# Two-layer backbone with Fourier mixing, gated convolution and routed expert layers

A Trainium2 kernel in raw Bass, and a series of changes to it. Each change is traced through the code, then its result is given.

The kernel is one program per engine inside a `nc.Block()`, with semaphores as the only ordering between engines and buffers placed by hand in one arena, many of them overlapping in different phases. Layer 0 mixes the sequence by folded Fourier tables and layer 1 by a gated convolution; each then runs a top-2 router over 16 experts. In `residual`, VectorE scales a PSUM product into `XS[m % 2]` and adds it to `X`; in `hidden` it forms the normalised rows `H`, which are stored to `h_dram` and transposed on TensorE for the router. Token rows are gathered by index into `XG`, transposed into `XT`, and multiplied by the gate, up and down weights of the expert of each slot. `link` makes VectorE wait for its own instruction through `dve_step`, and counts such as `h_ready`, `x_ready` and `y_mm` carry tiles between engines.

## The inputs

The reference program's inputs, by name, type and shape:

~~~text
x: float32 [1, 1024, 1024]
c: float32 [1, 1024]
ctx: float32 [1, 256, 1024]
c_ctx: float32 [1024]
w_ada: float32 [2, 1024, 6144]
b_ada: float32 [2, 6144]
norm_mix: float32 [2, 1024]
norm_ffn: float32 [2, 1024]
fourier_w_out: float32 [1, 1024, 1024]
conv_w_in: float32 [1, 1024, 3072]
conv_w: float32 [1, 3, 1024]
conv_w_out: float32 [1, 1024, 1024]
mla_w_in: float32 [0, 1024, 448]
mla_q_norm: float32 [0, 256]
mla_kv_norm: float32 [0, 128]
mla_w_uq: float32 [0, 256, 3072]
mla_w_ukv: float32 [0, 128, 4096]
mla_q_gain: float32 [0, 192]
mla_k_gain: float32 [0, 192]
mla_w_out: float32 [0, 2048, 1024]
gqa_w_in: float32 [0, 1024, 1536]
gqa_q_gain: float32 [0, 64]
gqa_k_gain: float32 [0, 64]
gqa_sink: float32 [0, 16]
gqa_w_out: float32 [0, 1024, 1024]
router_w: float32 [1024, 16]
router_bias: float32 [16]
moe_w_gate: float32 [2, 16, 1024, 256]
moe_w_up: float32 [2, 16, 1024, 256]
moe_w_down: float32 [2, 16, 256, 1024]
~~~

## The kernel

This version passes the check below. Parts that the changes do not touch are left out, as marked.

~~~python
import numpy as np
from contextlib import ExitStack
import concourse.bass as bass
from concourse import mybir
P = 128
SEQ, D = 1024, 1024
NT = SEQ // P
NC = D // P
BANK = 512
GROUPS, GROUP = 4, 256
EXPERTS, EGROUPS, PER_GROUP, TOP = 16, 4, 4, 2
FF = 256
PAIRS = SEQ * TOP
MAX_SLOTS = (PAIRS + EXPERTS * (P - 1)) // P
ADA = 6 * D
ADA_BLOCK = 256
N_ADA = ADA // ADA_BLOCK
EPS = 1e-6
TILES = [(1, 2), (257, 2), (513, 2), (769, 2), (2, 4), (514, 4), (4, 8), (0, 8)]
N_FOLD = 384
N_FREQ = 640
N_TABLE = 4 * 512 + 2 * 256 + 256 + 256 + 6 * P
def dft_tables():
    n = np.arange(512)[:, None]
    def pos(rows, k):
        a = 2 * np.pi * ((n[:rows] * k[None, :]) % SEQ) / SEQ
        t = np.concatenate([np.cos(a), np.sin(a)], 1) / np.sqrt(SEQ * GROUP)
        return t.reshape(rows // P, P, -1).transpose(1, 0, 2).reshape(P, -1)
    j = np.arange(256)
    parts = [pos(512, 2 * j + 1), pos(256, 4 * j[:128] + 2), pos(128, 8 * j[:128] + 4), pos(128, 8 * j[:128])]
    d = np.arange(P)[:, None]
    for parity in range(2):
        a = 2 * np.pi * ((d * (2 * j[None, :128] + parity)) % GROUP) / GROUP
        parts += [np.cos(a), np.sin(a), -np.sin(a)]
    return np.concatenate(parts, 1).astype(np.float32)
C_IDENT, C_ONES, C_LOWER, C_ROW = 0, 128, 256, 384
C_PRIO, C_TRI, C_STEP, C_TOKEN, C_SLOT = 512, 516, 772, 780, 788
N_CONST = 788 + 40
def shape_constants():
# ... lines 40 to 50 left out
    t[:, C_SLOT:C_SLOT + 40] = np.arange(40)
    return t
def backbone(nc, x, c, w_ada, b_ada, norm_mix, norm_ffn, fourier_w_out, conv_w_in, conv_w, conv_w_out,
             router_w, router_bias, moe_w_gate, moe_w_up, moe_w_down, tables, constants, out):
    f32, f32r, i32, u32 = mybir.dt.float32, mybir.dt.float32r, mybir.dt.int32, mybir.dt.uint32
    ALU, ACT, X_AXIS = mybir.AluOpType, mybir.ActivationFunctionType, mybir.AxisListType.X
    top = ExitStack()
    ds = bass.ds
    def sem(name):
        return top.enter_context(nc.semaphore(name))
    def width(shape):
        n = 4
        for k in shape[1:]:
            n *= k
        return n
    class Region:
        def __init__(self, start):
            self.at = start
        def put(self, name, shape, dt=f32):
            t = nc.alloc_sbuf_tensor_at(name, shape, dt, offset=self.at)
            self.at += (width(shape) + 31) // 32 * 32
            return t
    x_rows, out_rows = x[0], out[0]
    arena = top.enter_context(nc.sbuf_tensor("arena", [P, (nc.sbuf_bytes_remaining - 1024) // 4], f32))
    base = (nc.sbuf_base - width(arena.shape) + 31) // 32 * 32
    keep = Region(base)
    X = keep.put("X", [P, NT, D])
    XS = [keep.put(f"XS{i}", [P, D]) for i in range(2)]
    ROWS = keep.put("ROWS", [P, 4, D])
    G1, GS2, SH2, G2 = (ROWS[:, i, :] for i in range(4))
    K = keep.put("K", [P, N_CONST])
    ident, ones, lower = (K[:, a:a + P] for a in (C_IDENT, C_ONES, C_LOWER))
    RW = keep.put("RW", [P, NC, EXPERTS])
    RB = keep.put("RB", [P, EXPERTS])
    CW = keep.put("CW", [P, 3, NC])
    CC = keep.put("CC", [P, NC])
    SC = keep.put("SC", [P, NC])
    NM = keep.put("NM", [P, 2, NC])
    AC = keep.put("AC", [P, 3, NC])
    SHS = keep.put("SHS", [P, 2, GROUPS])
    SS, VAR, SD, RS, RT = (keep.put(n, [P, NT]) for n in ("SS", "VAR", "SD", "RS", "RT"))
    TOKI = keep.put("TOKI", [P, MAX_SLOTS], u32)
    WOF = keep.put("WOF", [P, MAX_SLOTS])
    SEID = keep.put("SEID", [P, MAX_SLOTS + 1], i32)
    POSI = keep.put("POSI", [P, TOP, NT], u32)
    SQ = keep.put("SQ", [P, D])
    ada_at = keep.at
    ACC = keep.put("ACC", [P, ADA])
    WA = [keep.put(f"WA{i}", [P, NC, ADA_BLOCK]) for i in range(2)]
    fourier_at = keep.at
    phase = keep.at
    PT = Region(base).put("PT", [P, NC, 2, N_FREQ])
    r = Region(base + width(PT.shape))
    FAB = r.put("FAB", [P, 2, D])
    FAA = r.put("FAA", [P, 2, D])
    r = Region(fourier_at)
    XN = r.put("XN", [P, NT, D])
    fold_at = r.at
    FB = r.put("FB", [P, 4, D])
    fa_at = r.at
    FA = r.put("FA", [P, 4, D])
    tables_at = r.at
    TB = r.put("TB", [P, N_TABLE])
    ef_at = r.at
    EF = [r.put(f"EF{i}", [P, 2, 2, N_FREQ]) for i in range(2)]
    assert r.at <= base + width(arena.shape) - 32, (r.at - base, width(arena.shape))
    r = Region(fa_at)
    FAAB = r.put("FAAB", [P, D])
    FAAA = r.put("FAAA", [P, D])
    WAE = Region(ef_at).put("WAE", [P, 2, NC, ADA_BLOCK])
    FT = Region(fourier_at).put("FT", [P, NC, SEQ])
    WF = Region(fold_at).put("WF", [P, NC, D])
    VS = Region(ada_at - width(SQ.shape)).put("VS", [P, 2, N_FOLD])
    ST = Region(ada_at - width(SQ.shape)).put("ST", [EXPERTS, SEQ])
    r = Region(phase)
    WGU = [r.put(f"WGU{i}", [P, NC, 2 * FF]) for i in range(2)]
    WD = [r.put(f"WD{i}", [P, FF // P, D]) for i in range(2)]
    XG = [r.put(f"XG{i}", [P, D]) for i in range(2)]
    XT = [r.put(f"XT{i}", [P, NC, P]) for i in range(2)]
    YO = [r.put(f"YO{i}", [P, D]) for i in range(2)]
    HE = [r.put(f"HE{i}", [P, FF]) for i in range(2)]
    HET = [r.put(f"HET{i}", [P, FF // P, P]) for i in range(2)]
    SG = r.put("SG", [P, FF])
    NF0 = Region(tables_at).put("NF0", [P, D])
    r = Region(ada_at)
    H = [r.put(f"H{i}", [P, D]) for i in range(4)]
    HTM = [r.put(f"HTM{i}", [P, NC, P]) for i in range(2)]
    r = Region(phase)
    SMALL = r.put("SMALL", [P, 24, NT, EXPERTS])
    TINY = r.put("TINY", [P, 24, 40])
    ROWHOT = r.put("ROWHOT", [P, TOP * NT, P])
    SLOTHOT = r.put("SLOTHOT", [P, TOP * NT, 2, MAX_SLOTS])
    assert r.at <= base + width(arena.shape) - 32, (r.at - base, width(arena.shape))
    CG = [Region(phase + 4096 * i).put(f"CG{i}", [P, D]) for i in range(8)]
    r = Region(phase)
    HTH = r.put("HTH", [P, NC, SEQ], f32r)
    HTL = r.put("HTL", [P, NC, SEQ], f32r)
    zt_at = r.at
    ZT = r.put("ZT", [P, NC, SEQ])
    u_at = r.at
    U = r.put("U", [P, SEQ + 2])
    assert r.at <= base + width(arena.shape) - 32, (r.at - base, width(arena.shape))
    NF = Region(u_at).put("NF", [P, D])
    rows_at = base + width(X.shape) + 2 * width(XS[0].shape)
    r = Region(rows_at)
    WINL = [r.put(f"WINL{i}", [P, NC, P], f32r) for i in range(2)]
    WINH = [r.put(f"WINH{i}", [P, NC, P], f32r) for i in range(2)]
    r = Region(rows_at)
    WINR = [r.put(f"WINR{i}", [P, NC, P]) for i in range(2)]
    r = Region(ada_at - width(SQ.shape))
    CB = [r.put(f"CB{i}", [P, BANK]) for i in range(2)]
    r = Region(base + width(X.shape))
    HTF = [r.put(f"HTF{i}", [P, SEQ]) for i in range(2)]
    r = Region(base + width(X.shape))
    Z, BB = r.put("Z", [P, SEQ]), r.put("BB", [P, SEQ])
    XN2 = Region(zt_at).put("XN2", [P, NT, D])
    WOR = Region(phase).put("WOR", [P, NC, D])
    r = Region(phase)
    WOL, WOH = r.put("WOL", [P, NC, D], f32r), r.put("WOH", [P, NC, D], f32r)
    r = Region(ada_at + width(ACC.shape))
    ZH = [r.put(f"ZH{i}", [P, NC, P], f32r) for i in range(2)]
    ZL = [r.put(f"ZL{i}", [P, NC, P], f32r) for i in range(2)]
    PS = top.enter_context(nc.psum_tensor("PS", [P, 8, BANK], f32))
    def bank(i, n=1):
        return PS[:, i:i + n, :].rearrange("p b n -> p (b n)")
    h_dram = [nc.dram_tensor(f"h_dram{i}", [SEQ, D], f32, kind="Internal").ap() for i in range(2)]
    y_dram = [nc.dram_tensor(f"y_dram{i}", [MAX_SLOTS * P, D], f32, kind="Internal").ap() for i in range(2)]
    consts_in, small_in, c_in, tables_in = sem("consts_in"), sem("small_in"), sem("c_in"), sem("tables_in")
    bias_in, norm_row_in, out_done = (
        sem(n) for n in ("bias_in", "norm_row_in", "out_done"))
# ... lines 181 to 187 left out
    gathered = [[sem(f"gathered{layer}_{i}") for i in range(2)] for layer in range(2)]
    wgu_in = [sem(f"wgu_in{i}") for i in range(2)]
    wd_in = [sem(f"wd_in{i}") for i in range(2)]
    y_stored = [sem(f"y_stored{i}") for i in range(2)]
    cg_in = [sem(f"cg_in{i}") for i in range(8)]
    (y_filled, scores_T, pt_scaled, rs_ready, scaled, acc_clear, wa_used, silu_c, sq_done, var_ready, sd_ready, folds, cols_mm, cols_ready, step1_mm, pt_act,
     pt_dve, ef_ready, step2_mm, vs_ready, ft_act, ft_dve, rows_mm, row_evac, y_mm, x_ready, h_ready, h_tr,
     hT_ready, router_mm, scores_tr, mask_ready, rank_mm, hot_ready, table_mm, routed, xt_tr, xt_act, xt_dve,
     gu_mm, silu_g, he_ready, he_tr, heT_ready, yd_mm, yo_ready, added, xn2_ready, conv_tr, hT_act,
     win_free, wout_high, wout_low, z_high, z_low, win_high, win_low, hT_high, hT_dve, cin_mm, cb_ready, bb_ready, u_ready, z_ready, u_zero) = (
        sem(n) for n in ("y_filled scores_T pt_scaled rs_ready scaled acc_clear wa_used silu_c sq_done var_ready sd_ready folds cols_mm cols_ready step1_mm "
                         "pt_act pt_dve ef_ready step2_mm vs_ready ft_act ft_dve rows_mm row_evac y_mm x_ready "
                         "h_ready h_tr hT_ready router_mm scores_tr mask_ready rank_mm hot_ready table_mm routed "
                         "xt_tr xt_act xt_dve gu_mm silu_g he_ready he_tr heT_ready yd_mm yo_ready added "
                         "xn2_ready conv_tr hT_act win_free wout_high wout_low z_high z_low win_high win_low hT_high hT_dve cin_mm cb_ready bb_ready u_ready z_ready u_zero").split())
    act_step, dve_step = sem("act_step"), sem("dve_step")
    block = top.enter_context(nc.Block())
    PAIR_LOOPS = (MAX_SLOTS - 3) // 2
    PARTS = (1, 2, 0)
    NORMS = ((0, 1, 2, 3), (4, 5), (6,), (7,))
    ADA_MIXER = 2 * D // ADA_BLOCK
    ADA_EARLY = ADA_MIXER // 4
    ADA_LOADS = ADA_EARLY + (N_ADA - ADA_MIXER) // 2
    WA_ALL = [WA[0][:], WA[1][:], WAE[:, 0], WAE[:, 1]]
    ALWAYS = PAIRS // P // 2
    SLOTS_OF = [(MAX_SLOTS + 1) // 2, MAX_SLOTS // 2]
    def ada_columns(layer, b):
        return w_ada[layer].rearrange("(p k) n -> p k n", k=NC)[:, :, ds(b * ADA_BLOCK, ADA_BLOCK)]
    def load_ada(sp, layer, b, par):
        sp.dma_start(WA_ALL[par], ada_columns(layer, b)).then_inc(wa_in[par], 16)
    def tile_of(t, m):
        first, step = TILES[m]
        return t[:, :, first:first + (P - 1) * step + 1:step]
    def fill_unused(sp, layer):
        rows = y_dram[layer].rearrange("s (c n) -> s c n", n=P)
        with sp.Fori(PAIRS // P, MAX_SLOTS) as s:
            sp.dma_start(rows[ds(s * P, P), :, :], ones[:, None, :].to_broadcast([P, NC, P])).then_inc(y_filled, 16)
    def slots_used(engine):
        return engine.value_load(SEID[0:1, MAX_SLOTS:MAX_SLOTS + 1], min_val=PAIRS // P, max_val=MAX_SLOTS)
    @block.sync
    def _(sp):
# ... lines 229 to 233 left out
        sp.dma_start(TB[:], tables).then_inc(tables_in, 16)
        for b in range(ADA_MIXER):
            if b >= 4:
                sp.wait_ge(wa_used, b - 3)
            load_ada(sp, 0, b, b % 4)
        for par in range(2):
            sp.wait_ge(wa_used, ADA_MIXER - 3 + par)
            load_ada(sp, 0, ADA_MIXER + par, par)
        with sp.Fori(ADA_MIXER // 2 + 1, N_ADA // 2) as i:
            for par in range(2):
                sp.wait_ge(wa_used, 2 * i + par - 1)
                load_ada(sp, 0, 2 * i + par, par)
        sp.wait_ge(consts_in, 16)
        fill_unused(sp, 0)
        def expert_of(s):
            return sp.value_load(SEID[0:1, ds(s, 1)], min_val=0, max_val=EXPERTS - 1)
        def load_gate_up(layer, e, par):
            for j, w in enumerate((moe_w_gate, moe_w_up)):
                src = w[layer].rearrange("e d f -> (e d) f")[ds(e * D, D), :].rearrange("(c p) f -> p c f", p=P)
                sp.dma_start(WGU[par][:, :, j * FF:(j + 1) * FF], src).then_inc(wgu_in[par], 16)
        def load_down(layer, e, par):
            src = moe_w_down[layer].rearrange("e f d -> (e f) d")[ds(e * FF, FF), :].rearrange("(f p) d -> p f d", p=P)
            sp.dma_start(WD[par][:], src).then_inc(wd_in[par], 16)
        def store_y(layer, s, par):
            sp.dma_start(y_dram[layer][ds(s * P, P), :], YO[par][:]).then_inc(y_stored[par], 16)
        def slot(layer, s, par, first=False, load2=True, load1=True):
            b = layer * MAX_SLOTS
            e2 = expert_of(s + 2) if load2 else None
            e1 = expert_of(s + 1) if load1 else None
            if load2:
                sp.wait_ge(gu_mm, s + (b + 1))
                load_gate_up(layer, e2, par)
            if load1:
                if not first:
                    sp.wait_ge(yd_mm, s + b)
                load_down(layer, e1, 1 - par)
            if not first:
                sp.wait_ge(yo_ready, s + b)
                store_y(layer, s - 1, 1 - par)
        for layer in range(2):
            for m in range(NT):
                sp.wait_ge(h_ready, layer * NT + m + 1)
                sp.dma_start(h_dram[layer][m * P:(m + 1) * P, :], H[m % 4][:]).then_inc(h_stored[m % 4], 16)
            sp.wait_ge(routed, layer + 1)
# ... lines 278 to 283 left out
            def pair(i):
                for k in range(2):
                    slot(layer, 2 * i + (1 + k), 1 - k)
            def skip_pair(i):
                for par in range(2):
                    n = layer * SLOTS_OF[par]
                    sp.wait_ge(wgu_in[par], i * 32 + (2 - par + n) * 32)
                    sp.sem_inc(wgu_in[par], 32)
                    sp.wait_ge(wd_in[par], i * 16 + (1 + n) * 16)
                    sp.sem_inc(wd_in[par], 16)
                    sp.wait_ge(y_stored[par], i * 16 + n * 16)
                    sp.sem_inc(y_stored[par], 16)
            def pair_if_used(i):
                with sp.If(used > 2 * i):
                    pair(i)
                with sp.Else():
                    skip_pair(i)
# ... lines 301 to 320 left out
            if layer == 0:
                def load_win(j, part, par):
                    src = conv_w_in[0].rearrange("(c p) (s n) -> p c s n", p=P, s=3)[:, :, part, ds(j * P, P)]
                    sp.dma_start(WINR[par][:], src).then_inc(win_in[par], 16)
                def load_ada_pair(j):
                    for k in range(2):
                        sp.wait_ge(wa_used, 2 * j + (N_ADA + ADA_MIXER + k - 1))
                        load_ada(sp, 1, 2 * j + (ADA_MIXER + k), k)
# ... lines 329 to 352 left out
        for m, (first, step) in enumerate(TILES):
            sp.wait_ge(added, 2 * NT + 2 * (m + 1))
            sp.dma_start(out_rows[ds(first, P, step=step), :], X[:, m, :]).then_inc(out_done, 16)
        sp.wait_ge(out_done, 16 * NT)
    @block.gpsimd
    def _(pool):
        def bias_row(layer):
            pool.memset(ACC[:], 0.0).then_inc(acc_clear, 1)
            pool.wait_ge(acc_clear, layer + 1)
            pool.dma_start(ACC[0:1, :], b_ada[layer:layer + 1, :]).then_inc(bias_in, 16)
        bias_row(0)
        def gather(layer, s, par):
            pool.indirect_dma_start(out=XG[par][:], out_offset=None, in_=h_dram[layer],
                                    in_offset=bass.IndirectOffsetOnAxis(ap=TOKI[:, s:s + 1], axis=0)
                                    ).then_inc(gathered[layer][par], 16)
        def slot(layer, s, par):
            pool.wait_ge(xt_tr, s + (layer * MAX_SLOTS + 1))
            gather(layer, s + 2, par)
# ... lines 371 to 390 left out
            for q in range(TOP * NT):
                n = layer * TOP * NT + q
                if q >= 8:
                    pool.wait_ge(added, n - 7)
                pool.indirect_dma_start(out=CG[q % 8][:], out_offset=None, in_=y_dram[layer],
                                        in_offset=bass.IndirectOffsetOnAxis(ap=POSI[:, q % 2, q // 2:q // 2 + 1], axis=0)
                                        ).then_inc(cg_in[q % 8], 16)
    @block.scalar
    def _(act):
        count = [0]
        def link(ins):
            count[0] += 1
            ins.then_inc(act_step, 1)
            act.wait_ge(act_step, count[0])
        with nc.allow_non_contiguous_dma(reason="vectors by channel, a few KB"):
            act.dma_start(CC[:], c[0].rearrange("(p k) -> p k", k=NC)).then_inc(c_in, 16)
            for i in range(2):
                act.dma_start(NM[:, i, :], norm_mix[i].rearrange("(k p) -> p k", p=P)).then_inc(small_in, 16)
            act.dma_start(RW[:], router_w.rearrange("(k p) e -> p k e", p=P)).then_inc(small_in, 16)
            act.dma_start(RB[:], router_bias.partition_broadcast(P)).then_inc(small_in, 16)
            for t in range(3):
                act.dma_start(CW[:, t, :], conv_w[0, t].rearrange("(k p) -> p k", p=P)).then_inc(small_in, 16)
        act.wait_ge(c_in, 16)
        nc.scalar.activation(SC[:], CC[:], ACT.Silu).then_inc(silu_c, 1)
        norms = {"squares": 0, "roots": 0}
        def squares(src, m):
            norms["squares"] += 1
            nc.scalar.activation(SQ[:], src, ACT.Square, accum_out=SS[:, m:m + 1]).then_inc(sq_done, 1)
            act.wait_ge(sq_done, norms["squares"])
        def root(tiles=range(NT)):
            cols = slice(tiles[0], tiles[-1] + 1)
            norms["roots"] += 1
            act.wait_ge(var_ready, norms["roots"])
            nc.scalar.activation(SD[:, cols], VAR[:, cols], ACT.Sqrt).then_inc(sd_ready, 1)
        for q in range(4):
            act.wait_ge(x_in[q], 32)
            squares(XN[:, q, :], q)
# ... lines 428 to 430 left out
        for t in (6, 3, 7):
            nc.scalar.activation(XN[:, t, :], XN[:, t, :], ACT.Copy, scale=RS[:, t:t + 1]).then_inc(scaled, 1)
        def pt_evac(dt):
            act.wait_ge(step1_mm, dt + 1)
            nc.scalar.activation(PT[:, dt, :, 0:256], bank(dt % 2).rearrange("p (s n) -> p s n", s=2),
                                 ACT.Copy).then_inc(pt_act, 1)
            nc.scalar.activation(PT[:, dt, :, 512:640], bank(3)[:, 0:256].rearrange("p (s n) -> p s n", s=2),
                                 ACT.Copy).then_inc(pt_act, 1)
        def pt_scale(g):
            act.wait_ge(pt_dve, 2 * g + 1)
            nc.scalar.activation(PT[:, 2 * g], PT[:, 2 * g], ACT.Copy,
                                 scale=AC[:, 1, 2 * g:2 * g + 1]).then_inc(pt_scaled, 1)
        def mix_evac(ch):
            act.wait_ge(step2_mm, ch + 1)
            if ch >= 2:
                act.wait_ge(ft_dve, ch - 1)
            b = 4 + 2 * (ch % 2)
            nc.scalar.activation(VS[:, ch % 2, :], bank(b + 1)[:, 0:N_FOLD], ACT.Copy).then_inc(vs_ready, 1)
            nc.scalar.activation(FT[:, ch, 768:1024].rearrange("p (b n) -> p b n", b=2), PS[:, b:b + 2, N_FOLD:BANK],
                                 ACT.Copy).then_inc(ft_act, 1)
# ... lines 451 to 467 left out
        for m, (first, step) in enumerate(TILES):
            act.dma_start(X[:, m, :], x_rows[ds(first, P, step=step), :]).then_inc(res_in[m], 16)
        def row_evac_act(n, row, b):
            act.wait_ge(rows_mm, n)
            nc.scalar.activation(row, bank(b, 2), ACT.Copy).then_inc(row_evac, 1)
        row_evac_act(1, G1, 6)
        def tile_high(m):
            if m >= 2:
                act.wait_ge(y_mm, NT + m - 1)
            nc.scalar.activation(ZH[m % 2][:], tile_of(ZT, m), ACT.Copy).then_inc(z_high, 1)
        for layer in range(2):
            def square_of(m):
                act.wait_ge(x_ready, layer * NT + m + 1)
                if layer == 1 and m < NT - 2:
                    tile_high(m + 2)
                squares(X[:, m, :], m)
            def transposed(m):
                act.wait_ge(h_tr, layer * NT + m + 1)
                if m >= 2:
                    act.wait_ge(router_mm, layer * NT + m - 1)
                nc.scalar.activation(HTM[m % 2][:].rearrange("p c n -> p (c n)"), bank(4, 2),
                                     ACT.Copy).then_inc(hT_ready, 1)
# ... lines 490 to 493 left out
            if layer == 0:
                act.dma_start(NF0[:], norm_ffn[0].partition_broadcast(P)).then_inc(norm_row_in, 16)
                row_evac_act(2, SH2, 4)
            square_of(4)
            if layer == 0:
# ... lines 499 to 518 left out
            def xt_evac(s, par):
                act.wait_ge(xt_tr, s + (layer * MAX_SLOTS + 1))
                nc.scalar.activation(XT[par][:, 0:4, :].rearrange("p c n -> p (c n)"), bank(0),
                                     ACT.Copy).then_inc(xt_act, 1)
            def slot(s, par, more=True):
                b = layer * MAX_SLOTS
                act.wait_ge(gu_mm, s + (b + 1))
                act.wait_ge(he_ready, s + b)
                nc.scalar.activation(SG[:], bank(2)[:, 0:FF], ACT.Silu).then_inc(silu_g, 1)
                if more:
                    xt_evac(s + 1, 1 - par)
            xt_evac(0, 0)
            if layer == 0:
                act.wait_ge(gu_mm, 1)
                nc.scalar.activation(SG[:], bank(2)[:, 0:FF], ACT.Silu).then_inc(silu_g, 1)
                xt_evac(1, 1)
            else:
# ... lines 536 to 557 left out
            if layer == 0:
# ... lines 559 to 563 left out
                for ch in range(NC):
# ... lines 565 to 568 left out
                    for a, n, tok, step in ((0, 4 * P, 1, 2), (4 * P, 2 * P, 2, 4), (6 * P, P, 4, 8), (7 * P, P, 0, 8)):
                        ins = nc.scalar.activation(HTF[ch % 2][:, tok:SEQ:step], src[:, a:a + n], ACT.Identity,
                                                   scale=AC[:, 1, ch:ch + 1], bias=AC[:, 0, ch:ch + 1])
                    ins.then_inc(hT_act, 1)
                def high(n, par, loads, used):
                    if used is not None:
                        act.wait_ge(cin_mm, used)
                    act.wait_ge(win_in[par], loads * 16)
                    nc.scalar.activation(WINH[par][:], WINR[par][:], ACT.Copy).then_inc(win_high, 1)
                def c_gate(j):
                    act.wait_ge(cin_mm, 3 * j + 1)
                    act.wait_ge(u_ready, 2 * j)
                    for half in range(2):
                        nc.scalar.activation(CB[half][:], bank(3 * half), ACT.Copy).then_inc(cb_ready, 1)
                def b_gate(j, read):
                    act.wait_ge(cin_mm, 3 * j + 3)
                    if read is not None:
                        act.wait_ge(z_ready, read)
                    for half in range(2):
                        nc.scalar.activation(BB[:, half * BANK:(half + 1) * BANK], bank(3 * half + 2),
                                             ACT.Copy).then_inc(bb_ready, 1)
# ... lines 590 to 614 left out
                row_evac_act(5, G1, 6)
                row_evac_act(6, SH2, 4)
                act.wait_ge(row_evac, 7)
                row_evac_act(8, G2, 4)
# ... lines 619 to 623 left out
    def _(dve):
        V = nc.vector
        count = [0]
        def link(ins):
            count[0] += 1
            ins.then_inc(dve_step, 1)
            dve.wait_ge(dve_step, count[0])
        norms = {"squares": 0, "roots": 0}
        def rstd(tiles=range(NT)):
            cols = slice(tiles[0], tiles[-1] + 1)
            var, rs, rt = VAR[:, cols], RS[:, cols], RT[:, cols]
            norms["squares"] += len(tiles)
            norms["roots"] += 1
# ... lines 637 to 646 left out
        for t in (0, 4, 1, 5, 2):
            V.tensor_scalar(XN[:, t, :], XN[:, t, :], RS[:, t:t + 1], None, ALU.mult).then_inc(scaled, 1)
        dve.wait_ge(scaled, NT)
        V.tensor_tensor(FB[:], XN[:, 0:4, :], XN[:, 4:8, :], ALU.subtract).then_inc(folds, 1)
# ... lines 651 to 656 left out
        def ada_block(dst, par, loads, step_at):
            dve.wait_ge(wa_in[par], loads * 16)
            for k in range(NC):
                ins = V.scalar_tensor_tensor(out=dst, in0=WA_ALL[par][:, k, :], scalar=SC[:, k:k + 1], in1=dst,
                                             op0=ALU.mult, op1=ALU.add)
                if k < NC - 1:
                    ins.then_inc(dve_step, 1)
                    dve.wait_ge(dve_step, step_at + (k + 1))
            ins.then_inc(wa_used, 1)
        def ada_first(b):
            ada_block(ACC[:, b * ADA_BLOCK:(b + 1) * ADA_BLOCK], b % 2, (b - ADA_MIXER) // 2 + 1 + ADA_EARLY, count[0])
            count[0] += NC - 1
        dve.wait_ge(small_in, 16 * 7)
        dve.wait_ge(bias_in, 16)
        dve.wait_ge(silu_c, 1)
        def pt_evac(dt):
            dve.wait_ge(step1_mm, dt + 1)
            V.tensor_copy(PT[:, dt, :, 256:512].rearrange("p s (k n) -> p k s n", k=2),
                          bank(2).rearrange("p (k s n) -> p k s n", k=2, s=2)).then_inc(pt_dve, 1)
# ... lines 676 to 692 left out
        def ef(g):
            dve.wait_ge(pt_scaled, g + 1)
            if g >= 2:
                dve.wait_ge(step2_mm, 2 * g - 2)
            a, b = PT[:, 2 * g], PT[:, 2 * g + 1]
            for i in range(2):
                ins = V.scalar_tensor_tensor(out=EF[g % 2][:, i], in0=b, scalar=AC[:, 1 + i, 2 * g + 1:2 * g + 2],
                                             in1=a, op0=ALU.mult, op1=ALU.add)
            link(ins)
            zero = EF[g % 2][:, :, 0, 512:513].rearrange("p i n -> p (i n)")
            V.tensor_tensor(zero, zero, SHS[:, :, g], ALU.add).then_inc(ef_ready, 1)
        def mix_evac(ch):
            dve.wait_ge(vs_ready, ch + 1)
            dve.wait_ge(ft_act, ch + 1)
            u, v = bank(4 + 2 * (ch % 2)), VS[:, ch % 2, :]
            V.tensor_tensor(FT[:, ch, 0:256], u[:, 0:256], v[:, 0:256], ALU.subtract)
            V.tensor_tensor(FT[:, ch, 512:640], u[:, 256:384], v[:, 256:384], ALU.subtract)
            V.tensor_tensor(FT[:, ch, 511:255:-1], u[:, 0:256], v[:, 0:256], ALU.add)
            V.tensor_tensor(FT[:, ch, 767:639:-1], u[:, 256:384], v[:, 256:384], ALU.add).then_inc(ft_dve, 1)
        ef(0)
        ef(1)
        for g in range(2, GROUPS):
            mix_evac(2 * g - 4)
            mix_evac(2 * g - 3)
            ef(g)
        for ch in range(4, NC):
            mix_evac(ch)
        for b in range(2, 8):
            ada_first(ADA_MIXER + b)
        def residual(n, m, b):
            dve.wait_ge(y_mm, n + 1)
            if n >= 2:
                dve.wait_ge(x_ready, n - 1)
            link(V.tensor_tensor(XS[m % 2][:], bank(b, 2), G1, ALU.mult))
            V.tensor_tensor(X[:, m, :], X[:, m, :], XS[m % 2][:], ALU.add).then_inc(x_ready, 1)
        def scale_row(layer, n, b):
            dve.wait_ge(norm_row_in, 16 * (layer + 1))
            dve.wait_ge(rows_mm, n)
            V.scalar_tensor_tensor(out=GS2, in0=bank(b, 2), scalar=1.0, in1=(NF if layer else NF0)[:], op0=ALU.add,
                                   op1=ALU.mult).then_inc(row_evac, 1)
        def tile_low(m):
            dve.wait_ge(z_high, m + 1)
            V.tensor_tensor(ZL[m % 2][:], tile_of(ZT, m), ZH[m % 2][:].bitcast(f32), ALU.subtract).then_inc(z_low, 1)
        for layer in range(2):
            n0 = layer * NT
            def branch_added(m):
                if layer == 0:
                    if m == 0:
                        dve.wait_ge(row_evac, 1)
                    dve.wait_ge(res_in[m], 16)
                residual(n0 + m, m, 2 * (m % 2))
                if layer == 1 and m < NT - 2:
                    tile_low(m + 2)
                if layer == 0 and m < 4:
                    for b in range(2):
                        ada_first(ADA_MIXER + 8 + 2 * m + b)
            def hidden(m):
                if m >= 4:
                    dve.wait_ge(h_stored[m % 4], 16 * (2 * layer + 1))
                    dve.wait_ge(h_tr, n0 + m - 3)
                link(V.scalar_tensor_tensor(out=H[m % 4][:], in0=X[:, m, :], scalar=RS[:, m:m + 1], in1=GS2,
                                            op0=ALU.mult, op1=ALU.mult))
                V.tensor_tensor(H[m % 4][:], H[m % 4][:], SH2, ALU.add).then_inc(h_ready, 1)
            for m in range(4):
                branch_added(m)
            if layer == 1:
                rstd(NORMS[0])
                dve.wait_ge(row_evac, 7)
                dve.wait_ge(rows_mm, 8)
                hidden(0)
                branch_added(4)
                hidden(1)
                hidden(2)
                branch_added(5)
                hidden(3)
            else:
                branch_added(4)
                dve.wait_ge(row_evac, 2)
                scale_row(0, 3, 6)
                branch_added(5)
                rstd(NORMS[0])
# ... lines 774 to 786 left out
            def t3(i):
                return SMALL[:, i]
            def g4(a):
                return a.rearrange("p m (g e) -> p (m g) e", g=EGROUPS)
            def tiny(i, n):
                return TINY[:, i, 0:n]
            def over_e(a, n):
                return a[:, :, None].to_broadcast([P, n, PER_GROUP])
            prio = K[:, C_PRIO:C_PRIO + PER_GROUP]
            MG = NT * EGROUPS
# ... lines 797 to 800 left out
            link(V.tensor_tensor(biased, scores, RB[:, None, :].to_broadcast([P, NT, EXPERTS]), ALU.add))
            def first_of(dst, src, best, n, prio_b, shape):
                link(V.tensor_tensor(eq_of(n), src, best, ALU.is_equal))
                link(V.tensor_tensor(rank_of(n), eq_of(n), prio_b, ALU.mult))
                link(V.tensor_reduce(tiny(3, n), rank_of(n), X_AXIS, ALU.max))
                link(V.tensor_tensor(dst, rank_of(n), tiny(3, n)[:, :, None].to_broadcast(shape), ALU.is_equal))
            def eq_of(n):
                return g4(eq) if n == MG else tiny(4, MG).rearrange("p (m g) -> p m g", g=EGROUPS)
            def rank_of(n):
                return g4(rank) if n == MG else tiny(5, MG).rearrange("p (m g) -> p m g", g=EGROUPS)
            prio_in = prio[:, None, :].to_broadcast([P, MG, PER_GROUP])
            prio_groups = prio[:, None, :].to_broadcast([P, NT, EGROUPS])
# ... lines 813 to 868 left out
            POS = POSI[:].rearrange("p r m -> p (r m)")
            SLOTI, ROWI = TINY[:, 18, 0:TOP * NT].bitcast(u32), TINY[:, 19, 0:TOP * NT].bitcast(u32)
# ... lines 871 to 876 left out
            A = TOP * NT
# ... lines 878 to 894 left out
            def heT_evac(s, par):
                dve.wait_ge(he_tr, s + (b + 1))
                V.tensor_copy(HET[par][:].rearrange("p f n -> p (f n)"), bank(3)[:, 0:FF]).then_inc(heT_ready, 1)
            def gated(s, par):
                dve.wait_ge(silu_g, s + (b + 1))
                V.tensor_tensor(HE[par][:], SG[:], bank(2)[:, FF:2 * FF], ALU.mult).then_inc(he_ready, 1)
            def xt_evac(s, par):
                dve.wait_ge(xt_tr, s + (b + 1))
                V.tensor_copy(XT[par][:, 4:8, :].rearrange("p c n -> p (c n)"), bank(1)).then_inc(xt_dve, 1)
            def y_evac(s, par, stored, never_stored=False):
                dve.wait_ge(yd_mm, s + (b + 1))
                if not never_stored:
                    dve.wait_ge(y_stored[par], stored * 16 + layer * SLOTS_OF[par] * 16)
                V.scalar_tensor_tensor(out=YO[par][:], in0=bank(4, 2), scalar=WOF[:, ds(s, 1)], in1=G2,
                                       op0=ALU.mult, op1=ALU.mult).then_inc(yo_ready, 1)
            def pair_slot(i, k):
                s, par = 2 * i + (1 + k), 1 - k
                heT_evac(s - 1, 1 - par)
                gated(s, par)
                xt_evac(s + 1, 1 - par)
                y_evac(s - 1, 1 - par, i)
# ... lines 916 to 926 left out
            def ada_of(i, k):
                if layer == 0:
                    ada_block(ACC[:, ds((2 * i + (k - 2)) * ADA_BLOCK, ADA_BLOCK)], k, i + ADA_LOADS,
                              (2 * i + (k - 2)) * (NC - 1) + count[0])
            def pair_if_used(i):
                with dve.If(used > 2 * i):
                    for k in range(2):
                        pair_slot(i, k)
                with dve.Else():
                    dve.wait_ge(yo_ready, 2 * i + b)
                    for sig in (heT_ready, he_ready, xt_dve, yo_ready):
                        dve.sem_inc(sig, 2)
# ... lines 939 to 970 left out
            for tiles in NORMS:
# ... lines 972 to 977 left out
                if layer == 0:
                    rstd(tiles)
                    for m in tiles:
                        V.tensor_scalar(XN2[:, m, :], X[:, m, :], RS[:, m:m + 1], None, ALU.mult).then_inc(xn2_ready, 1)
            if layer == 0:
                for ch in range(NC):
# ... lines 984 to 993 left out
                def low(n, par):
                    dve.wait_ge(win_high, n + 1)
                    V.tensor_tensor(WINL[par][:], WINR[par][:], WINH[par][:].bitcast(f32),
                                    ALU.subtract).then_inc(win_low, 1)
                def taps(j):
# ... lines 999 to 1004 left out
                    at = j * per_block + b1
                    V.tensor_scalar(Z[:], U[:, 1:SEQ + 1], CW[:, 1, ds(j, 1)], None, ALU.mult).then_inc(dve_step, 1)
                    dve.wait_ge(dve_step, at + 1)
                    V.scalar_tensor_tensor(out=Z[:], in0=U[:, 0:SEQ], scalar=CW[:, 0, ds(j, 1)], in1=Z[:],
# ... lines 1009 to 1012 left out
                def gate(j):
                    at = j * per_block + (3 + b1)
                    dve.wait_ge(dve_step, at)
                    dve.wait_ge(bb_ready, 2 * j + 2)
                    V.tensor_tensor(ZT[:, ds(j, 1), :].rearrange("p a n -> p (a n)"), Z[:], BB[:],
                                    ALU.mult).then_inc(z_ready, 1)
                    dve.wait_ge(z_ready, j + 1)
                    for k in range(2):
                        ada_block(ACC[:, ds((2 * j + (ADA_MIXER + k)) * ADA_BLOCK, ADA_BLOCK)], k,
                                  j + (ADA_LOADS + ADA_MIXER // 2 + 1), j * per_block + (3 + k * (NC - 1) + b1))
# ... lines 1023 to 1047 left out
    def _(pe):
        T = nc.tensor
        def columns():
            for j in range(2 * NC):
                ins = T.matmul(bank(6)[:, j:j + 1], ACC[:, j * P:(j + 1) * P], ones[:, 0:1], start=True, stop=True)
            ins.then_inc(cols_mm, 1)
        def row(piece, b):
            for h in range(2):
                ins = T.matmul(bank(b + h), ones, ACC[:, piece * D + h * BANK:piece * D + (h + 1) * BANK],
                               start=True, stop=True)
            ins.then_inc(rows_mm, 1)
# ... lines 1059 to 1137 left out
        for layer in range(2):
            n0, b0 = layer * NT, layer * MAX_SLOTS
            mixer_out = conv_out if layer else fourier_out
            def router(m):
                pe.wait_ge(hT_ready, n0 + m + 1)
                for ch in range(NC):
                    ins = T.matmul(bank(6, 2)[0:EXPERTS, m * P:(m + 1) * P], RW[:, ch, :], HTM[m % 2][:, ch, :],
                                   start=ch == 0, stop=ch == NC - 1)
                ins.then_inc(router_mm, 1)
            def hidden_transposed(m):
                if m == 0:
                    pe.wait_ge(row_evac, 4 * (layer + 1))
                else:
                    pe.wait_ge(hT_ready, n0 + m)
                pe.wait_ge(h_ready, n0 + m + 1)
                for ch in range(NC):
                    ins = T.transpose(bank(4, 2)[:, ch * P:(ch + 1) * P], H[m % 4][:, ch * P:(ch + 1) * P], ident)
                ins.then_inc(h_tr, 1)
# ... lines 1156 to 1174 left out
            pe.wait_ge(mask_ready, layer + 1)
            T.matmul(bank(0)[:, 0:P], lower, both, start=True, stop=True)
            T.matmul(bank(0)[:, P:2 * P], ones, both, start=True, stop=True).then_inc(rank_mm, 1)
            pe.wait_ge(hot_ready, 5 * (layer + 1))
            for a in range(TOP * NT):
                ins = T.matmul(bank(5)[:, 0:2 * MAX_SLOTS], ROWHOT[:, a, :], SLOTHOT[:, a].rearrange("p k s -> p (k s)"),
                               start=a == 0, stop=a == TOP * NT - 1)
            ins.then_inc(table_mm, 1)
            def transposes(s, par, nth):
                pe.wait_ge(gathered[layer][par], nth * 16)
                for ch in range(NC):
                    ins = T.transpose(bank(0, 2)[:, ch * P:(ch + 1) * P], XG[par][:, ch * P:(ch + 1) * P], ident)
                ins.then_inc(xt_tr, 1)
            def gate_up(s, par, nth):
                pe.wait_ge(xt_act, s + (b0 + 1))
                pe.wait_ge(xt_dve, s + (b0 + 1))
                pe.wait_ge(wgu_in[par], nth * 32 + layer * SLOTS_OF[par] * 32)
                for ch in range(NC):
                    ins = T.matmul(bank(2), XT[par][:, ch, :], WGU[par][:, ch, :], start=ch == 0, stop=ch == NC - 1)
                ins.then_inc(gu_mm, 1)
            def hidden_transposes(s, par):
                for f in range(FF // P):
                    ins = T.transpose(bank(3)[:, f * P:(f + 1) * P], HE[par][:, f * P:(f + 1) * P], ident)
                ins.then_inc(he_tr, 1)
            def down(s, par, nth):
                pe.wait_ge(heT_ready, s + (b0 + 1))
                pe.wait_ge(wd_in[par], nth * 16 + layer * SLOTS_OF[par] * 16)
                for h in range(2):
                    for f in range(FF // P):
                        ins = T.matmul(bank(4 + h), HET[par][:, f, :], WD[par][:, f, h * BANK:(h + 1) * BANK],
                                       start=f == 0, stop=f == FF // P - 1)
                ins.then_inc(yd_mm, 1)
            def slot(s, par, nth, prev_nth, next_nth, more=True, last=False):
                pe.wait_ge(he_ready, s + b0)
                if not last:
                    gate_up(s, par, nth)
                hidden_transposes(s - 1, 1 - par)
                if more:
                    transposes(s + 1, 1 - par, next_nth)
                pe.wait_ge(yo_ready, s + (b0 - 1))
                down(s - 1, 1 - par, prev_nth)
# ... lines 1216 to 1293 left out
INPUTS = ["x", "c", "w_ada", "b_ada", "norm_mix", "norm_ffn", "fourier_w_out", "conv_w_in", "conv_w", "conv_w_out",
          "router_w", "router_bias", "moe_w_gate", "moe_w_up", "moe_w_down"]
def kernel(**inputs):
    import numpy as _np
# ... lines 1298 to 1303 left out
    for name, value in given:
        a = _np.ascontiguousarray(value)
        arrays[f"in_{name}_dram"] = a
        args.append(nc.dram_tensor(f"in_{name}_dram", a.shape, _mybir.dt.from_np(a.dtype), kind="ExternalInput").ap())
    out = nc.dram_tensor("out_0_dram", (1, SEQ, D), _mybir.dt.float32, kind="ExternalOutput").ap()
    backbone(nc, *args, out)
    r = _run(nc, [arrays], core_ids=[0])
    return r.results[0]["out_0_dram"]
~~~

## The check

Each version is built for the chip and then run in the instruction-level simulator with its race detector on. The run must end, and the outputs must be finite and agree with the reference within bounds. A version can fail by a data race (a PSUM bank conflict among them), a semaphore race, a deadlock, NaN or inf, wrong values, a read of memory that it has not written, or a refusal by the build. The simulator fills memory that was never written with NaN and refuses most reads of bytes that still belong to an earlier tile.

## Change 1, to the kernel above

This one passes the check and is taken as given; a later change starts from it.

~~~diff
--- before.py
+++ after.py
@@ -719,8 +719,11 @@
             mix_evac(ch)
         for b in range(2, 8):
             ada_first(ADA_MIXER + b)
+        hiddens = [0]
         def residual(n, m, b):
             dve.wait_ge(y_mm, n + 1)
+            if hiddens[0]:
+                dve.wait_ge(h_ready, hiddens[0])
             if n >= 2:
                 dve.wait_ge(x_ready, n - 1)
             link(V.tensor_tensor(XS[m % 2][:], bank(b, 2), G1, ALU.mult))
~~~

## Change 2, on top of change 1

This one passes the check and is taken as given; some later changes start from it.

~~~diff
--- before.py
+++ after.py
@@ -123,7 +123,7 @@
     VS = Region(ada_at - width(SQ.shape)).put("VS", [P, 2, N_FOLD])
     ST = Region(ada_at - width(SQ.shape)).put("ST", [EXPERTS, SEQ])
     r = Region(phase)
-    WGU = [r.put(f"WGU{i}", [P, NC, 2 * FF]) for i in range(2)]
+    WGU = [r.put(f"WGU{i}", [P, 2, NC, FF]) for i in range(2)]
     WD = [r.put(f"WD{i}", [P, FF // P, D]) for i in range(2)]
     XG = [r.put(f"XG{i}", [P, D]) for i in range(2)]
     XT = [r.put(f"XT{i}", [P, NC, P]) for i in range(2)]
@@ -249,8 +249,8 @@
             return sp.value_load(SEID[0:1, ds(s, 1)], min_val=0, max_val=EXPERTS - 1)
         def load_gate_up(layer, e, par):
             for j, w in enumerate((moe_w_gate, moe_w_up)):
-                src = w[layer].rearrange("e d f -> (e d) f")[ds(e * D, D), :].rearrange("(c p) f -> p c f", p=P)
-                sp.dma_start(WGU[par][:, :, j * FF:(j + 1) * FF], src).then_inc(wgu_in[par], 16)
+                src = w[layer].rearrange("e d f -> (e d) f")[ds(e * D, D), :].rearrange("(p c) f -> p c f", p=P)
+                sp.dma_start(WGU[par][:, j], src).then_inc(wgu_in[par], 16)
         def load_down(layer, e, par):
             src = moe_w_down[layer].rearrange("e f d -> (e f) d")[ds(e * FF, FF), :].rearrange("(f p) d -> p f d", p=P)
             sp.dma_start(WD[par][:], src).then_inc(wd_in[par], 16)
@@ -406,7 +406,7 @@
             act.dma_start(CC[:], c[0].rearrange("(p k) -> p k", k=NC)).then_inc(c_in, 16)
             for i in range(2):
                 act.dma_start(NM[:, i, :], norm_mix[i].rearrange("(k p) -> p k", p=P)).then_inc(small_in, 16)
-            act.dma_start(RW[:], router_w.rearrange("(k p) e -> p k e", p=P)).then_inc(small_in, 16)
+            act.dma_start(RW[:], router_w.rearrange("(p k) e -> p k e", p=P)).then_inc(small_in, 16)
             act.dma_start(RB[:], router_bias.partition_broadcast(P)).then_inc(small_in, 16)
             for t in range(3):
                 act.dma_start(CW[:, t, :], conv_w[0, t].rearrange("(k p) -> p k", p=P)).then_inc(small_in, 16)
@@ -749,13 +749,19 @@
                 if layer == 0 and m < 4:
                     for b in range(2):
                         ada_first(ADA_MIXER + 8 + 2 * m + b)
+            def by_row(t, order):
+                return t.rearrange(order, c=NC)
             def hidden(m):
                 if m >= 4:
                     dve.wait_ge(h_stored[m % 4], 16 * (2 * layer + 1))
                     dve.wait_ge(h_tr, n0 + m - 3)
-                link(V.scalar_tensor_tensor(out=H[m % 4][:], in0=X[:, m, :], scalar=RS[:, m:m + 1], in1=GS2,
+                if hiddens[0]:
+                    dve.wait_ge(h_ready, hiddens[0])
+                hiddens[0] += 1
+                link(V.scalar_tensor_tensor(out=XS[m % 2][:], in0=X[:, m, :], scalar=RS[:, m:m + 1], in1=GS2,
                                             op0=ALU.mult, op1=ALU.mult))
-                V.tensor_tensor(H[m % 4][:], H[m % 4][:], SH2, ALU.add).then_inc(h_ready, 1)
+                V.tensor_tensor(by_row(H[m % 4][:], "p (c q) -> p q c"), by_row(XS[m % 2][:], "p (q c) -> p q c"),
+                                by_row(SH2, "p (q c) -> p q c"), ALU.add).then_inc(h_ready, 1)
             for m in range(4):
                 branch_added(m)
             if layer == 1:
@@ -1193,7 +1199,7 @@
                 pe.wait_ge(xt_dve, s + (b0 + 1))
                 pe.wait_ge(wgu_in[par], nth * 32 + layer * SLOTS_OF[par] * 32)
                 for ch in range(NC):
-                    ins = T.matmul(bank(2), XT[par][:, ch, :], WGU[par][:, ch, :], start=ch == 0, stop=ch == NC - 1)
+                    ins = T.matmul(bank(2), XT[par][:, ch, :], WGU[par][:, :, ch, :], start=ch == 0, stop=ch == NC - 1)
                 ins.then_inc(gu_mm, 1)
             def hidden_transposes(s, par):
                 for f in range(FF // P):
~~~

## Change 3, to the kernel above

~~~diff
--- before.py
+++ after.py
@@ -406,7 +406,7 @@
             act.dma_start(CC[:], c[0].rearrange("(p k) -> p k", k=NC)).then_inc(c_in, 16)
             for i in range(2):
                 act.dma_start(NM[:, i, :], norm_mix[i].rearrange("(k p) -> p k", p=P)).then_inc(small_in, 16)
-            act.dma_start(RW[:], router_w.rearrange("(k p) e -> p k e", p=P)).then_inc(small_in, 16)
+            act.dma_start(RW[:], router_w.rearrange("(p k) e -> p k e", p=P)).then_inc(small_in, 16)
             act.dma_start(RB[:], router_bias.partition_broadcast(P)).then_inc(small_in, 16)
             for t in range(3):
                 act.dma_start(CW[:, t, :], conv_w[0, t].rearrange("(k p) -> p k", p=P)).then_inc(small_in, 16)
~~~

The change loads `RW` with the router's channels split as `(p k)` in place of `(k p)`, so each partition receives consecutive rows of `router_w`. Two things are to be checked: whether `RW[:, ch, :]` and `HTM[m % 2][:, ch, :]` hold the same channel on each partition in `router`, and whether `small_in` still reaches the count that its waiters expect.

In `hidden`, both operations on `H[m % 4]` keep the channel order of `X`, so column 128ch + p of `H` is channel 128ch + p. `hidden_transposed` turns columns `ch * P:(ch + 1) * P` into partitions, and `transposed` copies them into `HTM`; partition p of `HTM[m % 2][:, ch, :]` is channel 128ch + p. The new load `"(p k) e -> p k e"` with p = 128 and k = 8 puts row 8p + ch of `router_w` at `RW[:, ch, :]` on partition p. The two agree only where 7p = 127ch, which holds for p = 0, ch = 0 and for p = 127, ch = 7. The other 1022 of 1024 channels meet the weights of another channel.

For `small_in` the loads are still two of `NM`, one of `RW`, one of `RB` and three of `CW`, each adding 16. That is 112, which `dve.wait_ge(small_in, 16 * 7)` asks for, so nothing hangs and all bytes have landed.

`router` sums these wrong products into `bank(6, 2)`. The scores are finite but wrong, tokens go to the wrong experts, and `out` carries the error.

Verdict: it gives wrong values.

Result: the version gave wrong values.

~~~text
output 0 (1, 1024, 1024): relative error 2.957e-01 (under 2e-2 is asked for); farthest at (0, 707, 643): -0.2121051400899887 for 2.7672600746154785
~~~

## Change 4, on top of change 2

~~~diff
--- before.py
+++ after.py
@@ -406,7 +406,7 @@
             act.dma_start(CC[:], c[0].rearrange("(p k) -> p k", k=NC)).then_inc(c_in, 16)
             for i in range(2):
                 act.dma_start(NM[:, i, :], norm_mix[i].rearrange("(k p) -> p k", p=P)).then_inc(small_in, 16)
-            act.dma_start(RW[:], router_w.rearrange("(p k) e -> p k e", p=P)).then_inc(small_in, 16)
+            act.dma_start(RW[:], router_w.rearrange("(k p) e -> p k e", p=P)).then_inc(small_in, 16)
             act.dma_start(RB[:], router_bias.partition_broadcast(P)).then_inc(small_in, 16)
             for t in range(3):
                 act.dma_start(CW[:, t, :], conv_w[0, t].rearrange("(k p) -> p k", p=P)).then_inc(small_in, 16)
~~~

The change loads `RW` with channels split as `(k p)` in place of `(p k)`, and leaves `hidden` and the `WGU` loads as they are. Two things are to be checked: whether the `WGU` chunks still match the channel order of `XT`, and whether `RW[:, ch, :]` matches, partition by partition, the channels that `hidden` and `hidden_transposed` put in `HTM[m % 2][:, ch, :]`.

`WGU` is loaded by `"(p c) f -> p c f"`, so partition p of chunk ch holds row 8p + ch. `hidden` writes column 128c + q of `H` from column 8q + c of `XS[m % 2]` and `SH2`. The row is stored to `h_dram`, gathered into `XG` and transposed by blocks of 128 columns, which leaves channel 8p + ch on partition p of `XT[par][:, ch, :]`. The expert matmuls therefore pair equal channels.

`HTM` comes from the same `H`: `hidden_transposed` takes the same blocks of 128 columns, so partition p of `HTM[m % 2][:, ch, :]` is channel 8p + ch. `RW` is now loaded by `"(k p) e -> p k e"`, which places row 128ch + p there. 8p + ch equals 128ch + p only when 7p = 127ch, at (p, ch) = (0, 0) and (127, 7). In the contraction of `router`, 1022 of the 1024 terms multiply a channel by another channel's weight.

Every load still completes and every value is finite, so no wait or check of memory objects. The scores choose the wrong experts and weights for the tokens, and `out` is wrong.

Verdict: it gives wrong values.

Result: the version gave wrong values.

~~~text
output 0 (1, 1024, 1024): relative error 2.925e-01 (under 2e-2 is asked for); farthest at (0, 321, 389): -0.6511600017547607 for 2.782947540283203
~~~

## Change 5, on top of change 2

~~~diff
--- before.py
+++ after.py
@@ -719,11 +719,8 @@
             mix_evac(ch)
         for b in range(2, 8):
             ada_first(ADA_MIXER + b)
-        hiddens = [0]
         def residual(n, m, b):
             dve.wait_ge(y_mm, n + 1)
-            if hiddens[0]:
-                dve.wait_ge(h_ready, hiddens[0])
             if n >= 2:
                 dve.wait_ge(x_ready, n - 1)
             link(V.tensor_tensor(XS[m % 2][:], bank(b, 2), G1, ALU.mult))
@@ -755,9 +752,6 @@
                 if m >= 4:
                     dve.wait_ge(h_stored[m % 4], 16 * (2 * layer + 1))
                     dve.wait_ge(h_tr, n0 + m - 3)
-                if hiddens[0]:
-                    dve.wait_ge(h_ready, hiddens[0])
-                hiddens[0] += 1
                 link(V.scalar_tensor_tensor(out=XS[m % 2][:], in0=X[:, m, :], scalar=RS[:, m:m + 1], in1=GS2,
                                             op0=ALU.mult, op1=ALU.mult))
                 V.tensor_tensor(by_row(H[m % 4][:], "p (c q) -> p q c"), by_row(XS[m % 2][:], "p (q c) -> p q c"),
~~~

The change removes the `hiddens` counter and the `h_ready` waits that `residual` and `hidden` made on it before writing `XS[m % 2]`. Two things are to be checked: whether the remaining waits order every write of `XS[m % 2]` after the `hidden` add that last read it, and whether that add still reads `XS[m % 2]` only after the linked multiply has completed.

In layer 1 the code calls `hidden(0)` and then `branch_added(4)`. `hidden(0)` writes `XS[0]`, and its add reads `XS[0]` and increments `h_ready`. `branch_added(4)` goes straight into `residual` with n = 12 and m = 4, whose first instruction overwrites `XS[0]`, since 4 % 2 = 0. Its waits are now `y_mm` >= 13, a count of TensorE's products, and `x_ready` >= 11. The eleven increments for `x_ready` come from residual adds n = 0 to 10, all issued before `hidden(0)`. Neither count is raised by the add that reads `XS[0]`.

Place on the same queue does not close the gap: the VectorE page of the Trainium skill lets an instruction that is not held start before the previous one has finished. All operands here start in partition quadrant 0 and the add has no pointer scalar, so nothing holds the multiply.

Inside `hidden`, `link` still waits on `dve_step` for the first multiply before the add reads its result, so that order stands. The overwrite of `XS[0]` by `residual` against the read by the add of `hidden(0)` is unordered, which is a data race.

Verdict: it fails with a data race.

Result: the version failed with a data race.

~~~text
RaceCondition: Single-core race (core 0)
WRITE(XS0_50) without proper synchronization with prior op READ(XS0_50) which is DVE instruction #852, but this WRITE is only synchronized with DVE instructions through #851.
Prior Instruction I-4185 : DVE TensorTensor wait:S[dve_step]>=496 out=[dt.float32@H0_107_set:[[1024, 128], [1, 128], [128, 8]]] in=[dt.float32@XS0_50_set:[[1024, 128], [1, 1024]], dt.float32@ROWS_52_set+2048:[[4096, 128], [1, 1024]]] op=AluOpType.add  update:S[h_ready]++1
Current Instruction I-4188 : DVE TensorTensor wait:S[x_ready]>=11 out=[dt.float32@XS0_50_set:[[1024, 128], [1, 1024]]] in=[dt.float32@PS_set:[[4096, 128], [1, 1024]], dt.float32@ROWS_52_set:[[4096, 128], [1, 1024]]] op=AluOpType.mult  update:S[dve_step]++1
~~~
